# A change to a kernel

A Trainium2 kernel in raw Bass. Each change is traced through the code before it is run; then its result is given, and at the end why.

## The inputs

From the reference program:

~~~python
D_MODEL = 1024
BATCH = 1
SEQ = 256
DEPTH = 1
D_PLE = 256
M_HEADS = 4
M_QK = 128
M_V = 256
M_WIDTH = M_HEADS * M_V
M_CHUNK = 64
CONV_W = 4
A_HEADS = 8
A_DH = 64
A_WIDTH = A_HEADS * A_DH
IDX_HEADS = 8
IDX_DH = 64
TOPK_MAX = 256
Q_BLOCK = 128
REL_BUCKETS = 32
REL_MAX_DIST = 128
D_MIX = M_WIDTH + A_WIDTH
EPS = 1e-6
PROJ_SIZES = [
    M_HEADS * M_QK,
    M_HEADS * M_QK,
    M_WIDTH,
    M_WIDTH,
    M_WIDTH,
    2 * M_HEADS,
    A_WIDTH,
    A_WIDTH,
    A_WIDTH,
    A_WIDTH,
    IDX_HEADS * IDX_DH,
    IDX_DH,
    IDX_HEADS,
]
PROJ_TOTAL = int(sum(PROJ_SIZES))
SPLIT_POINTS = [int(v) for v in np.cumsum(PROJ_SIZES)[:-1]]
DEPTH_2 = 2
N_MIXERS = 4
GATHER_CHUNK = 16
MAX_POS_OFFSET = 4096
MLA_HEADS = 8
MLA_NOPE = 128
MLA_ROPE = 64
MLA_V = 128
MLA_Q_RANK = 256
MLA_KV_RANK = 256
ROPE_BASE = 10000.0
MOBA_HEADS = 8
MOBA_HD = 128
MOBA_BLOCK = 256
MOBA_TOPK = 3
NSA_HEADS = 8
NSA_GROUPS = 2
NSA_HD = 128
NSA_CMP_LEN = 32
NSA_CMP_STRIDE = 16
def setup_inputs(seed=0):
    out = dict(first_inputs(seed))
    for name, value in second_inputs(seed + 1).items():
        if name != "x":
            out[name + "_2"] = value
    return out
def setup_inputs(seed=0):
    import zlib
    import numpy as np
    out = dict(_drawn_inputs(seed))
    spreads = {}
    factors = {'ffn_conv_b_2': 8.0, 'mla_q_norm_2': 8.0, 'mla_kv_norm_2': 8.0}
    for name, (base, spread) in spreads.items():
        noise = np.random.default_rng([zlib.crc32(name.encode()), seed]).standard_normal(out[name].shape)
        drawn = base * np.exp(spread * noise) if base else spread * noise
        out[name] = __import__('jax').numpy.asarray(drawn.astype(out[name].dtype))
    for name, factor in factors.items():
        out[name] = (out[name] * factor).astype(out[name].dtype)
    return out
~~~

## The kernel

This version passes the check below. Parts that the changes do not touch are left out, as marked.

~~~python
import numpy as np
import concourse.bass as bass
from concourse import mybir
from contextlib import ExitStack
BIG = 1e30
COLS = [("norm_in", 8), ("conv_w", 32), ("fconv_w", 132), ("fconv_b", 44), ("q_norm", 2), ("kv_norm", 2),
        ("mod_b", 96), ("c", 8), ("b_gate", 2), ("inv_freq", 1), ("sign", 1), ("nf", 8), ("ln", 64)]
CONSTS = [("ident", 128), ("ones", 256), ("cm", 256), ("cmT", 256)]
def spans(table):
    out, at = {}, 0
    for name, n in table:
        out[name] = (at, at + n)
# ... lines 13 to 28 left out
    def put(self, i):
        if i >= 0:
            self.free.append(i)
# ... lines 32 to 71 left out
def order():
    steps = []
    def add(*step):
        steps.append(step)
    bank, raw, part, wk = Turn(8), Turn(7), Turn(4), Turn(3)
# ... lines 77 to 95 left out
    class Stream:
        soon, share, turn, still = [], POOL_PART[0], 0.0, False
        at, lows, ready, tasks, loads = 0, 0, [], [], []
# ... lines 99 to 130 left out
        def done(self, p):
            if p[0] not in lost:
                part.put(p[0])
            self.step(1.0)
# ... lines 135 to 183 left out
        for cb in range(blocks):
# ... lines 185 to 201 left out
    def transposed(tag, nk, kind, ks=None, apart=False, filled=()):
# ... lines 203 to 244 left out
    for _ in range(3):
# ... lines 246 to 400 left out
    def attention(task, per, finish, may=lambda h: True):
        lag, n = 3, 16
        ps, pts, outs = {}, {}, {}
# ... lines 404 to 436 left out
        for _ in attention("dsa", 2, fin_dsa):
# ... lines 438 to 511 left out
    def gain(tag, name, off, bias):
        for n in range(1 + bias):
            g = load(("row", name, off + n * 1024))
            add("gain", tag, n, g)
            free_raw(g)
            yield
# ... lines 518 to 552 stand in the diff
        def second(u, ends):
            g = held.pop(0)
# ... lines 555 to 567 stand in the diff
                for e in range(2):
                    w = W.next(f"ffn_o{i}", 2 * u + e)
                    for t in range(2):
                        for cb in range(2):
                            o = outs[t][cb]
                            add("fo", i, u, t, e, cb, w, g, o, prior("bank", o), False, t == 1 and cb == 1)
                    W.done(w[1])
            gp.put(g[0])
        for u in range(11):
            if i and u == 8:
                final.extend([load(("row", "ln", 6144)), load(("row", "ln", 7168))])
            def eva(j, b):
# ... lines 580 to 582 left out
                W.soon.append(lambda: add("gelu", i, u, s))
            def evb(j, b):
# ... lines 585 to 587 left out
                held.append(g)
# ... lines 589 to 594 left out
    gn[0] = W.beside(gain("g0", "norm_final", 0, False), 0.7)
# ... lines 596 to 634 left out
    proj_a("ot0", 8, "mla_o", 0, 2, lambda t, cb, b: resid(0, 0, t, cb, b), True, with_heads(0, mt))
    mla_end = ("fill", *bank_last(steps))
    add("ln_fin", 0, 0, 1, 512)
# ... lines 638 to 640 left out
    gn[0] = W.beside(gain("g1", "ln", 0, True), 0.7)
# ... lines 642 to 648 left out
    add("ln_fin", 1, 0, 1, 512)
# ... lines 650 to 652 left out
    gn[0] = W.beside(gain("g2", "ln", 2048, True), 0.7)
# ... lines 654 to 658 left out
    proj_a("ot1", 8, "moba_o", 0, 2, lambda t, cb, b: resid(0, 1, t, cb, b), True, with_heads(1, moba))
    moba_end = ("fill", *bank_last(steps))
    add("ln_fin", 0, 1, 1, 512)
    mod[1] = MOD_PACE[6]
    modulated(1, 1)
# ... lines 664 to 672 stand in the diff
class Dry:
    def op(self, *args, **kw):
        return self
    wait_ge = then_inc = dma_start = matmul = transpose = activation = copy = memset = reciprocal = op
    tensor_tensor = tensor_scalar = scalar_tensor_tensor = tensor_copy = tensor_reduce = tensor_tensor_scan = op
    max = match_replace = bn_stats = bn_aggr = op
def build(nc, D, out):
    f32, f32r, i32 = mybir.dt.float32, mybir.dt.float32r, mybir.dt.int32
    ALU, ACT, AX = mybir.AluOpType, mybir.ActivationFunctionType, mybir.AxisListType
    MUL, ADD, SUB, MAX, MIN = ALU.mult, ALU.add, ALU.subtract, ALU.max, ALU.min
    ctx = ExitStack()
    with ctx:
# ... lines 685 to 690 left out
        ps = [ctx.enter_context(nc.psum_tensor(f"ps{i}", [128, 512], f32))[:, :] for i in range(8)]
        cst = sb("cst", NCONST)
        cols = sb("cols", NCOL)
        X = sb("X", 2048)[:, :].rearrange("p (t n) -> p t n", t=2)
        XTr = sb("XT", 4096, f32r)
# ... lines 696 to 701 left out
        wk = [sb(f"wk{i}", 512)[:, :] for i in range(3)]
# ... lines 703 to 745 left out
        raw = [ring_t[:, i * 1024:(i + 1) * 1024] for i in range(7)]
# ... lines 747 to 758 left out
        XT, MX, PT2, CT, OT = halves(XTr, 0, 8), halves(ra, 0, 12), halves(ra, 6144, 2), halves(ra, 0, 4), \
# ... lines 760 to 765 left out
        nmx, smx, fs, st, mv2, cs4 = tiny(16), tiny(16), tiny(4), tiny(24), tiny(8), tiny(4)
# ... lines 767 to 797 left out
        def column(tag, k):
            if tag == "u":
                return K("norm_in", k), None, ("cols",)
            if tag == "cq":
                return (K("q_norm", k) if k < 2 else K("kv_norm", k - 2)), None, None
            i, which = int(tag[1]), int(tag[2])
            m = MC[i]
            a, s = (24, 16) if which else (8, 0)
            return m[:, a + k:a + k + 1], m[:, s + k:s + k + 1], ("mod", i, 4 if which else 1)
# ... lines 807 to 819 left out
        def done(e, *key, also=(), by=1):
            name = f"{key[0]}_{e}"
            if name not in sems:
                sems[name] = ctx.enter_context(nc.semaphore("s_" + name))
            counts[name] = counts.get(name, 0) + by
            for k in (key, *also):
                assert dry[0] and k not in values or values.get(k) == (sems[name], counts[name]), k
                values[k] = sems[name], counts[name]
            return sems[name], by
        def new(e, *keys):
            got = []
            for k in keys:
                if isinstance(k, list):
                    got += new(e, *k)
                elif k is not None and not dry[0]:
                    sem, value = values[k]
                    if seen[e].get(sem.name, 0) < value:
                        seen[e][sem.name] = value
                        got.append((sem, value))
            return got
        def tensor(pe):
# ... lines 841 to 844 left out
            for kind, *a in steps:
                if kind == "tr":
                    tag, k, ts, b, before = a
                    for i in range(2):
                        for t in ts:
                            src, event = source(tag, t, k + i)
# ... lines 851 to 905 left out
                elif kind == "fo":
# ... lines 907 to 910 left out
                    c, cs = slice(e_ * 256 + t * 128, e_ * 256 + (t + 1) * 128), slice(cb * 512, (cb + 1) * 512)
# ... lines 912 to 1031 left out
                elif kind == "pv":
# ... lines 1033 to 1036 left out
                    for j in range(t + 1):
                        if task == "dsa":
                            l, event = av[:, j, h * 64:(h + 1) * 64], ("av", j)
                        else:
                            l, event = vv[:, j, h * 128:(h + 1) * 128], ("v", int(task == "moba"), j, h // 4)
                        for e in new("P", ("tp", task, i), event, before):
# ... lines 1043 to 1049 left out
        def vector(ve):
            def taps(o_of, b, s, src, scale, n_taps, first, topic, key, freed):
                events = [first, first]
                for tap in range(n_taps - 2, -1, -1):
                    sh = n_taps - 1 - tap
                    for q in range(2):
                        o = o_of(q)
                        for e in new("V", events[q]):
                            ve.wait_ge(*e)
                        ve.scalar_tensor_tensor(o[:, sh:256], src[:, q * 256:(q + 1) * 256 - sh], scale(tap, q),
                                                o[:, sh:256], MUL, ADD).then_inc(
                            *done("V", topic, *key, tap, q, also=freed if tap == 0 and q == 1 else []))
                        events[q] = (topic, *key, tap, q)
            ve.memset(half_neg, -0.5).then_inc(*done("V", "half"))
            for kind, *a in steps:
                if kind == "zero":
                    ve.memset(zero, 0.0).then_inc(*done("V", "zero"))
                elif kind == "hi" and a[5] == "V":
                    u, slot, p, before, n, _ = a
                    for e in new("V", ("ld", *slot), before):
                        ve.wait_ge(*e)
                    ve.tensor_copy(parts[p[0]][:, 0:n], raw[slot[0]][:, 0:n]).then_inc(*done("V", "hi", u))
                elif kind == "lo" and a[4] == "V":
# ... lines 1073 to 1076 left out
                    ve.tensor_tensor(w[:, 1024:1024 + n], raw[slot[0]][:, 0:n], w[:, 0:n].bitcast(f32), SUB).then_inc(
                        *done("V", "lo", u, also=[("raw", *slot)]))
                elif kind == "rms1":
# ... lines 1080 to 1086 left out
                    ve.tensor_scalar(Y[:, t, 0:512], X[:, t, 0:512], ss[:, t:t + 1], None, MUL).then_inc(
                        *done("V", "rms1", t, 0))
                elif kind == "xt_s":
                    tag, k, b = a
                    d, k0 = split_of(tag)
                    for i in range(2):
                        scale, _, event = column(tag, k + i)
                        for e in new("V", ("xt_hi", tag, k, 0), ("xt_hi", tag, k, 1), event):
                            ve.wait_ge(*e)
                        ve.scalar_tensor_tensor(d[1][k + i], ps[b[0]][:, i * 256:(i + 1) * 256], scale,
                                                d[0][k + i].bitcast(f32), MUL, SUB).then_inc(
                            *done("V", "xt", tag, k + i, also=[("bank", *b)] if i else []))
                elif kind == "xt_hl":
                    tag, k, b = a
                    d, k0 = split_of(tag)
                    q = (k0 + k) // 2
                    for e in new("V", ("xt_hi", tag, k)):
                        ve.wait_ge(*e)
                    ve.tensor_tensor(d[3][q], ps[b[0]], d[2][q].bitcast(f32), SUB).then_inc(
                        *done("V", "xt", tag, k, also=[("xt", tag, k + 1), ("bank", *b)]))
                elif kind == "xt_m" and a[1] != 6:
                    tag, k, b, s, before = a
                    for i in range(2):
                        scale, shift, event = column(tag, k + i)
                        for e in new("V", ("tr", tag, k), before, event):
# ... lines 1112 to 1119 stand in the diff
                    ve.tensor_tensor(XT[3][k // 2], wk[s[0]], XT[2][k // 2].bitcast(f32), SUB).then_inc(
                        *done("V", "xt", tag, k, also=[("xt", tag, k + 1), ("wk", *s)]))
                elif kind == "cact":
                    for e in new("V", ("cact_t",)):
                        ve.wait_ge(*e)
                    ve.scalar_tensor_tensor(cact, cact, 1.0, K("c", 0, 8), ADD, MUL).then_inc(*done("V", "cact", 0))
# ... lines 1126 to 1129 left out
                elif kind == "mod_v":
                    i, m, k, s, before = a
                    x = acc[m % 2]
                    for e in new("V", ("ld", *s), before if k == 0 else ("mod_v", i, m, k - 1)):
                        ve.wait_ge(*e)
                    if k == 0:
                        ins = ve.tensor_scalar(x, raw[s[0]], cactr[:, 0:1], None, MUL)
                    else:
                        ins = ve.scalar_tensor_tensor(x, raw[s[0]], cactr[:, 32 * k:32 * k + 1], x, MUL, ADD)
                    ins.then_inc(*done("V", "mod_v", i, m, k, also=[("raw", *s)]))
                elif kind in ("mod_pe", "mod_pv"):
                    i, m, cb, b, _, br = a
                    r, cs = 0 if m == 2 else 1, slice(cb * 512, (cb + 1) * 512)
                    if br is not None:
                        for e in new("V", ("mod_pe", i, m, cb), ("ld", *br), ("r2", r) if i else None):
                            ve.wait_ge(*e)
                        ve.tensor_tensor(R2[:, r, cs], ps[b[0]], raw[br[0]][:, cs], ADD).then_inc(
                            *done("V", "mod_ev", i, m, cb,
                                  also=[("bank", *b)] + ([("raw", *br), ("mod", i, m)] if cb else [])))
# ... lines 1149 to 1157 left out
                        ve.tensor_tensor(o_, x, b_, ADD).then_inc(*done("V", "mod_ev", i, m, 0, also=[("bank", *b)]))
# ... lines 1159 to 1164 left out
                    ve.tensor_scalar(a_, a_, 1.0, None, ADD).then_inc(*done("V", "mod_c", i, m, 0))
# ... lines 1166 to 1171 left out
                        ve.tensor_tensor(o_, a_, b_, MUL).then_inc(*done("V", "mod_c", i, m, 1))
                        for e in new("V", ("mod_c", i, m, 1)):
                            ve.wait_ge(*e)
                        ve.tensor_tensor(s_, s_, o_, ADD).then_inc(*done("V", "mod_c", i, m, 2))
                        for e in new("V", ("mod_c", i, m, 2)):
                            ve.wait_ge(*e)
                    ve.tensor_tensor(a_, a_, g_, MUL).then_inc(*done("V", "mod_c", i, m, 3, also=[("mod", i, m)]))
# ... lines 1179 to 1182 left out
                    ve.tensor_copy(grow, ps[b[0]][0:8, 0:384]).then_inc(*done("V", "grow", also=[("bank", *b)]))
# ... lines 1184 to 1193 left out
                elif kind == "gate":
# ... lines 1195 to 1198 left out
                        ve.scalar_tensor_tensor(BC, FS, -1.0, FS, MUL, MAX).then_inc(*done("V", "gate", 0))
# ... lines 1200 to 1202 left out
                        ve.tensor_scalar(BC, BC, 1.0, None, ADD).then_inc(*done("V", "gate", 2, 0))
                        for e in new("V", ("gate", 0)):
                            ve.wait_ge(*e)
                        ve.tensor_scalar(FS, FS, 0.0, None, MIN).then_inc(*done("V", "gate", 2, 1))
                    elif n == 4:
                        for e in new("V", ("gate", 3), ("gate", 2, 1)):
                            ve.wait_ge(*e)
                        ve.tensor_tensor(FS, FS, BC, SUB).then_inc(*done("V", "gate", 4, 0))
# ... lines 1211 to 1214 left out
                    elif n == 5:
                        for e in new("V", ("gate", 4, 1), ("gev", 2)):
                            ve.wait_ge(*e)
                        ve.tensor_tensor(ARr, ARr, BC, SUB).then_inc(*done("V", "gate", 5, 0))
                        for e in new("V", ("gate", 5, 0)):
                            ve.wait_ge(*e)
                        ve.tensor_tensor_scan(MR, ARr, ARr, 0.0, MAX, MAX).then_inc(*done("V", "gate", 5, 1))
# ... lines 1222 to 1224 left out
                        ve.tensor_scalar(NM, MR, -1.0, None, MUL).then_inc(*done("V", "gate", 6, 0))
                        for e in new("V", ("gate", 6, 0)):
                            ve.wait_ge(*e)
                        ve.tensor_tensor(MR, MR, BC, ADD).then_inc(*done("V", "gate", 6, 1))
# ... lines 1229 to 1257 left out
                    ve.tensor_scalar(s1, s0, -2e38, -BIG, ALU.is_ge, MUL).then_inc(*done("V", "ix_f", t))
# ... lines 1259 to 1283 left out
                    ve.tensor_copy(av[:, t, :], ps[b[0]]).then_inc(*done("V", "av", t, also=[("bank", *b)]))
# ... lines 1285 to 1288 left out
                    ve.tensor_copy(acol, ps[b[0]][:, 8:16]).then_inc(*done("V", "ml_ac", also=[("bank", *b)]))
# ... lines 1290 to 1306 left out
                    ve.tensor_scalar(o, ps[b[0]][:, 256:257], -1.0, None, MUL).then_inc(*done("V", "ml_d", h, t, 0))
# ... lines 1308 to 1344 left out
                    ve.tensor_reduce(nmx[:, i:i + 1], p, AX.X, MAX, negate=True).then_inc(*done("V", "nmx", task, i))
# ... lines 1346 to 1353 left out
                    ve.tensor_scalar(p, p, smx[:, i:i + 1], None, MUL).then_inc(*done("V", "norm", task, i, 1))
# ... lines 1355 to 1374 left out
                    ve.tensor_scalar(hss, hss, 16.0 / 256, 16e-6, MUL, ADD).then_inc(*done("V", "ml_ms"))
# ... lines 1376 to 1405 left out
                    ve.tensor_tensor(o, o, ps[b[0]], ADD).then_inc(*done("V", "wo", t, cb, also=[("bank", *b)]))
                elif kind == "pt2":
                    for e in new("V", ("pt2_hi",)):
                        ve.wait_ge(*e)
                    ve.tensor_tensor(PT2[3][0], pT, PT2[2][0].bitcast(f32), SUB).then_inc(*done("V", "pt2"))
                elif kind == "tab":
# ... lines 1412 to 1418 left out
                        ve.tensor_copy(posf, posi[:, 0:258]).then_inc(*done("V", "posf"))
# ... lines 1420 to 1431 left out
                        ve.tensor_scalar(kk, ang, 1.0 / TWO_PI, 0.25 * q, MUL, ADD).then_inc(*done("V", "tab_k", q, 0))
                        for e in new("V", ("tab_k", q, 0)):
                            ve.wait_ge(*e)
                        ve.tensor_scalar(kk, kk, MAGIC, None, ADD).then_inc(*done("V", "tab_k", q, 1))
                        for e in new("V", ("tab_k", q, 1)):
                            ve.wait_ge(*e)
                        ve.tensor_scalar(kk, kk, -MAGIC, None, ADD).then_inc(*done("V", "tab_k", q, 2))
                        continue
                    tab, src, event = cosT if q else sinT, ang, ("tab_k", q, 2)
                    for c, cc in enumerate((C1, C2, TWO_PI - C1 - C2)):
# ... lines 1442 to 1445 left out
                        src, event = tab, ("tab_r", q, c)
                    if q:
                        for e in new("V", event):
                            ve.wait_ge(*e)
                        ve.tensor_scalar(tab, tab, TWO_PI / 4, None, ADD).then_inc(*done("V", "tab_r", q, 3))
                        event = ("tab_r", q, 3)
                    for e in new("V", event):
                        ve.wait_ge(*e)
                    ve.tensor_scalar(tab, tab, 3.1415925, -3.1415925, MIN, MAX).then_inc(*done("V", "tab_c", q))
                elif kind == "dist":
# ... lines 1456 to 1459 left out
                    ve.tensor_scalar(o, posf[:, 0:256], posf[:, 256 + t:257 + t], None, SUB).then_inc(
# ... lines 1461 to 1463 left out
                    ve.scalar_tensor_tensor(o, o, -1.0, o, MUL, MAX).then_inc(*done("V", "dist_d", t, 1))
                    for e in new("V", ("dist_d", t, 1)):
                        ve.wait_ge(*e)
                    ve.tensor_tensor(o[:, 0:n], o[:, 0:n], C("cm", 256 - n, 256), SUB).then_inc(*done("V", "dist", t))
                elif kind == "ev_gate":
                    t, cb, b, s, _ = a
                    cs = slice(cb * 512, (cb + 1) * 512)
                    for e in new("V", ("gate_t", t, cb), ("ple", t, cb)):
                        ve.wait_ge(*e)
                    ve.scalar_tensor_tensor(wk[s[0]], wk[s[0]], 1.0, PL[:, t, cs], ADD, MUL).then_inc(
# ... lines 1474 to 1476 left out
                    ve.scalar_tensor_tensor(X[:, t, cs], wk[s[0]], 0.5, X[:, t, cs], MUL, ADD).then_inc(
# ... lines 1478 to 1483 left out
                    ve.tensor_tensor(f0, f0, fs[:, 2 * t + 1:2 * t + 2], ADD).then_inc(*done("V", "rms2_m", t, 0))
                    for e in new("V", ("rms2_m", t, 0)):
                        ve.wait_ge(*e)
                    ve.tensor_scalar(f0, f0, 1.0 / 1024, 1e-6, MUL, ADD).then_inc(*done("V", "rms2_m", t, 1))
                elif kind == "rms2_x":
# ... lines 1489 to 1491 left out
                    ve.tensor_scalar(X[:, t, 0:512], X[:, t, 0:512], fs[:, 2 * t:2 * t + 1], None, MUL).then_inc(
                        *done("V", "rms2_x", t, 0))
                elif kind == "gain":
                    tag, n, g = a
                    x = {"g0": "m00", "g1": "m01", "g2": "m10", "g3": "m11"}[tag]
                    for e in new("V", [("xt", x, k) for k in range(8)], ("gain_a", tag, n),
                                 ("gain", tag, n - 1, 0) if n else None):
                        ve.wait_ge(*e)
                    ve.tensor_tensor(X[:, 0, :], X[:, 0, :], raw[g[0]], ADD if n else MUL).then_inc(
                        *done("V", "gain", tag, n, 0))
                elif kind == "res_m":
                    r, i, t, cb, b, s, before = a
                    for e in new("V", ("fill", *b), ("mod", i, 5 if r else 2), before):
                        ve.wait_ge(*e)
# ... lines 1506 to 1513 stand in the diff
                        ve.wait_ge(*e)
                    ve.tensor_tensor(x, x, wk[s[0]], ADD).then_inc(*done("V", "res_a", r, i, t, cb, also=[("wk", *s)]))
                elif kind == "res_s":
                    r, i, t, cb = a
                    for e in new("V", ("res_a", r, i, t, cb)):
                        ve.wait_ge(*e)
                    ve.bn_stats(st[:, (2 * t + cb) * 6:(2 * t + cb) * 6 + 6], X[:, t, cb * 512:(cb + 1) * 512]).then_inc(
                        *done("V", "res_s", r, i, t, cb))
                elif kind == "res_z":
                    r, i, t = a
                    m = mv2[:, t * 4:t * 4 + 4]
                    for e in new("V", ("res_s", r, i, t, 0), ("res_s", r, i, t, 1)):
                        ve.wait_ge(*e)
                    ve.bn_aggr(m[:, 0:2], grid(st[:, t * 12:(t + 1) * 12], 2)).then_inc(*done("V", "res_v", r, i, t, 0))
                    for e in new("V", ("res_v", r, i, t, 0)):
                        ve.wait_ge(*e)
                    ve.tensor_scalar(m[:, 2:3], m[:, 1:2], 1.0, 1e-5, MUL, ADD).then_inc(*done("V", "res_v", r, i, t, 1))
                elif kind == "ln_fin":
                    r, i, t, cut = a
                    m = mv2[:, t * 4:t * 4 + 4]
                    for e in new("V", ("res_z", r, i, t)):
# ... lines 1535 to 1539 left out
                    ve.tensor_scalar(X[:, t, 0:cut], X[:, t, 0:cut], m[:, 2:3], m[:, 3:4], MUL, ADD).then_inc(
                        *done("V", "ln", r, i, t, 0))
# ... lines 1542 to 1581 left out
                    taps(lambda q: wk[s[0]][:, q * 256:(q + 1) * 256], b, s, ps[b[0]],
                         lambda tap, q: K("fconv_w", i * 66 + 22 * tap + 2 * u + q), 3, [("ffn_3", i, u)],
                         "ffn_a", (i, u), [("bank", *b)])
                elif kind == "ffn_g":
                    i, u, b, s, g, _ = a
                    for e in new("V", ("fill", *b), ("gelu", i, u)):
# ... lines 1588 to 1602 stand in the diff
                    u, slot, p, before, n, _ = a
                    for e in new("A", ("ld", *slot), before):
                        ac.wait_ge(*e)
                    ac.copy(parts[p[0]][:, 0:n], raw[slot[0]][:, 0:n]).then_inc(*done("A", "hi", u))
                elif kind == "rms1":
                    t, = a
                    for e in new("A", ("x", t)):
                        ac.wait_ge(*e)
                    ac.activation(Y[:, t, :], X[:, t, :], ACT.Square, accum_out=ss[:, t:t + 1]).then_inc(
# ... lines 1612 to 1614 left out
                    ac.activation(Y[:, t, 512:1024], X[:, t, 512:1024], ACT.Copy, scale=ss[:, t:t + 1]).then_inc(
                        *done("A", "rms1", t, 1))
                elif kind == "xt_s":
                    tag, k, b = a
                    d, k0 = split_of(tag)
                    for i in range(2):
                        scale, _, event = column(tag, k + i)
                        for e in new("A", ("tr", tag, k), event):
                            ac.wait_ge(*e)
                        ac.activation(d[0][k + i], ps[b[0]][:, i * 256:(i + 1) * 256], ACT.Copy, scale=scale).then_inc(
                            *done("A", "xt_hi", tag, k, i))
                elif kind == "xt_hl":
                    tag, k, b = a
                    d, k0 = split_of(tag)
                    for e in new("A", ("tr", tag, k)):
                        ac.wait_ge(*e)
                    ac.copy(d[2][(k0 + k) // 2], ps[b[0]]).then_inc(*done("A", "xt_hi", tag, k))
                elif kind == "xt_m":
                    tag, k, b, s, before = a
                    if k == 6:
                        for i in range(2):
                            scale, shift, event = column(tag, k + i)
                            for e in new("A", ("tr", tag, k), before, event):
                                ac.wait_ge(*e)
                            ins = ac.activation(wk[s[0]][:, i * 256:(i + 1) * 256],
# ... lines 1640 to 1645 stand in the diff
                elif kind == "cact":
                    for e in new("A", ("cols",)):
                        ac.wait_ge(*e)
                    ac.activation(cact, K("c", 0, 8), ACT.Tanh, scale=0.5).then_inc(*done("A", "cact_t"))
                elif kind == "mod_sum":
# ... lines 1651 to 1653 left out
                    ac.copy(msum[m % 2], ps[b[0]][:, 0:256]).then_inc(*done("A", "mod_sum", i, m, also=[("bank", *b)]))
# ... lines 1655 to 1664 left out
                elif kind == "gev":
# ... lines 1666 to 1668 left out
                    ac.activation(wk[s[0]][64:72, 0:256], ps[b[0]][64:72, 0:256], ACT.Copy, scale=8.0 ** -0.5).then_inc(
# ... lines 1670 to 1679 left out
                elif kind == "iw":
# ... lines 1681 to 1683 left out
                    ac.copy(iw, ps[b[0]][:, 0:16]).then_inc(*done("A", "iw", also=[("bank", *b)]))
                elif kind == "ix_s":
# ... lines 1686 to 1689 left out
                    ac.activation(wk[s[0]][:, 0:2 * n], ps[b[0]][:, 0:2 * n], ACT.Relu, scale=0.125).then_inc(
                        *done("A", "ix_r", t, g, also=[("bank", *b)]))
                elif kind == "conv":
                    j, b, s, before = a
                    for i in range(2):
                        for e in new("A", ("fill", *b), before, ("cols",)):
                            ac.wait_ge(*e)
                        ac.activation(wq[s[0]][:, i * 256:(i + 1) * 256], ps[b[0]][:, i * 256:(i + 1) * 256], ACT.Copy,
                                      scale=K("conv_w", 24 + j + i)).then_inc(*done("A", "conv_3", j, i))
                elif kind == "silu_t":
# ... lines 1700 to 1702 left out
                    ac.activation(wq[th[0]], wq[s[0]], ACT.Tanh, scale=0.5).then_inc(*done("A", "silu_t", j))
                elif kind == "ev_mv" and a[3] == "A":
# ... lines 1705 to 1707 left out
                    ac.copy(mv[:, t, 2 * cb:2 * cb + 2, 0:256], grid(ps[b[0]], 2)).then_inc(
                        *done("A", "mv", t, cb, also=[("bank", *b)]))
                elif kind == "ev_av" and a[2] == "A":
# ... lines 1711 to 1713 left out
                    ac.copy(av[:, t, :], ps[b[0]]).then_inc(*done("A", "av", t, also=[("bank", *b)]))
                elif kind == "ml_cols":
# ... lines 1716 to 1718 left out
                    ac.activation(em, ps[b[0]][:, 0:8], ACT.Exp, scale=-1.0).then_inc(*done("A", "ml_em"))
# ... lines 1720 to 1725 left out
                elif kind == "ml_o":
# ... lines 1727 to 1731 left out
                    ac.activation(o, ps[b[0]][:, 0:256], ACT.Copy, scale=rdn[:, i:i + 1]).then_inc(
# ... lines 1733 to 1737 left out
                elif kind == "ev_aqk":
# ... lines 1739 to 1741 left out
                    ac.activation(aqk[:, j:j + 2, :], grid(ps[b[0]], 2), ACT.Copy,
                                  scale=0.125 if j < 4 else 1.0).then_inc(
                        *done("A", "aqk", j, also=[("aqk", j + 1), ("bank", *b)]))
                elif kind == "ev_az":
# ... lines 1746 to 1748 left out
                    ac.activation(azT[:, j:j + 2, :], grid(ps[b[0]], 2), ACT.Tanh, scale=0.5).then_inc(
                        *done("A", "az_t", j))
                elif kind == "sc":
# ... lines 1752 to 1755 left out
                    ac.activation(p, p, ACT.Exp, bias=nmx[:, i:i + 1], accum_out=smx[:, i:i + 1]).then_inc(
# ... lines 1757 to 1825 left out
                elif kind == "ln_fin":
# ... lines 1827 to 1830 left out
                    ac.activation(X[:, t, cut:1024], X[:, t, cut:1024], ACT.Identity, bias=m[:, 3:4],
                                  scale=m[:, 2:3]).then_inc(*done("A", "ln", r, i, t, 1))
# ... lines 1833 to 1840 left out
                elif kind == "ev_k" and a[3] == "A":
# ... lines 1842 to 1844 left out
                    ac.copy(kT[:, h:h + 2, :], grid(ps[b[0]], 2)).then_inc(
                        *done("A", "k", i, h, also=[("k", i, h + 1), ("bank", *b)]))
                elif kind == "ev_v" and a[4] == "A":
# ... lines 1848 to 1850 left out
                    ac.copy(vv[:, t, cb * 512:(cb + 1) * 512], ps[b[0]]).then_inc(
                        *done("A", "v", i, t, cb, also=[("bank", *b)]))
                elif kind == "ev_q" and a[2] == "A":
# ... lines 1854 to 1856 left out
                    ac.copy(qT[:, h:h + 2, :], grid(ps[b[0]], 2)).then_inc(
                        *done("A", "q", 0, h, also=[("q", 0, h + 1), ("bank", *b)]))
                elif kind == "ev_q3":
# ... lines 1860 to 1862 left out
                    ac.activation(qT[:, h:h + 2, :], grid(ps[b[0]], 2), ACT.Copy, scale=128.0 ** -0.5).then_inc(
                        *done("A", "q", 1, h, also=[("q", 1, h + 1), ("bank", *b)]))
                elif kind == "ffn_a":
                    i, u, b, s, before = a
                    for q in range(2):
                        for e in new("A", ("fill", *b), before, ("cols",)):
                            ac.wait_ge(*e)
                        ins = ac.activation(wk[s[0]][:, q * 256:(q + 1) * 256], ps[b[0]][:, q * 256:(q + 1) * 256],
                                            ACT.Identity, bias=K("fconv_b", i * 22 + 2 * u + q),
                                            scale=K("fconv_w", i * 66 + 44 + 2 * u + q))
# ... lines 1873 to 1878 left out
                elif kind == "ffn_g":
# ... lines 1880 to 1882 left out
                    ac.copy(gp[g[0]][:, 0:512], wk[s[0]]).then_inc(*done("A", "ffn_hi", i, u))
        def pool(po):
            for kind, *a in steps:
                if kind == "hi" and a[5] == "G":
                    u, slot, p, before, n, _ = a
                    for e in new("G", ("ld", *slot), before):
                        po.wait_ge(*e)
                    po.tensor_copy(parts[p[0]][:, 0:n], raw[slot[0]][:, 0:n]).then_inc(*done("G", "hi", u))
                elif kind == "lo" and a[4] == "G":
                    u, slot, p, n, _ = a
                    for e in new("G", ("hi", u)):
                        po.wait_ge(*e)
                    w = parts[p[0]]
                    po.tensor_tensor(w[:, 1024:1024 + n], raw[slot[0]][:, 0:n], w[:, 0:n].bitcast(f32), SUB).then_inc(
                        *done("G", "lo", u, also=[("raw", *slot)]))
                elif kind == "rms1":
                    t, = a
                    for e in new("G", ("rms1_ms", t), ("half",)):
                        po.wait_ge(*e)
                    po.tensor_tensor(ss[:, t:t + 1], ss[:, t:t + 1], half_neg[:, 0:1], ALU.pow).then_inc(
                        *done("G", "rms1_rs", t))
                elif kind == "xt_lo" and a[1] == 4:
                    tag, k, s = a
                    for e in new("G", ("xt_hi", tag, k)):
                        po.wait_ge(*e)
                    po.tensor_tensor(XT[3][k // 2], wk[s[0]], XT[2][k // 2].bitcast(f32), SUB).then_inc(
                        *done("G", "xt", tag, k, also=[("xt", tag, k + 1), ("wk", *s)]))
                elif kind == "grow":
                    for e in new("G", ("grow",)):
                        po.wait_ge(*e)
                    po.dma_start(gscr, grow).then_inc(*done("G", "tg", by=16))
                elif kind == "tb":
                    for e in new("G", ("tg",)):
                        po.wait_ge(*e)
                    po.dma_start(TB.bitcast(f32), bass.AP(gscr.tensor, 0, [[1, 128], [384, 8], [1, 256]])
                                 ).then_inc(*done("G", "tb", by=16))
                elif kind == "one":
                    for t in range(2):
                        for e in new("G", ("silu", 6)):
                            po.wait_ge(*e)
                        po.memset(mv[:, t, :, 256:257], 1.0).then_inc(*done("G", "one", t))
                elif kind == "ml_rs":
                    for e in new("G", ("ml_ms",), ("half",)):
                        po.wait_ge(*e)
                    po.tensor_tensor(hss, hss, half_neg[:, 0:8], ALU.pow).then_inc(*done("G", "ml_rs"))
                elif kind == "rms2_r":
                    t, = a
                    f0 = fs[:, 2 * t:2 * t + 1]
                    for e in new("G", ("rms2_m", t, 1), ("half",)):
                        po.wait_ge(*e)
                    po.tensor_tensor(f0, f0, half_neg[:, 0:1], ALU.pow).then_inc(*done("G", "rms2_r", t))
                elif kind == "gain":
                    tag, n, g = a
                    x = {"g0": "m00", "g1": "m01", "g2": "m10", "g3": "m11"}[tag]
                    for e in new("G", [("xt", x, k) for k in range(8)], ("gain_a", tag, n), ("gain", tag, n, 0),
                                 ("gain", tag, n - 1, 1) if n else None):
# ... lines 1939 to 1951 stand in the diff
                    for e in new("G", ("res_v", r, i, t, 1), ("half",)):
                        po.wait_ge(*e)
                    po.tensor_tensor(m[:, 2:3], m[:, 2:3], half_neg[:, 0:1], ALU.pow).then_inc(
                        *done("G", "res_z", r, i, t))
                elif kind == "ev_cq":
                    t = a[0]
                    for e in new("G", ("cq_ms", t), ("half",)):
                        po.wait_ge(*e)
                    po.tensor_tensor(cs4[:, 2 * t:2 * t + 2], cs4[:, 2 * t:2 * t + 2], half_neg[:, 0:2],
                                     ALU.pow).then_inc(*done("G", "cq_rs", t))
                elif kind == "rope":
                    key, b, s, _ = a
                    for e in new("G", ("rope_m", key, 0), ("rope_m", key, 1)):
                        po.wait_ge(*e)
                    po.tensor_tensor(kr if key == "kr" else qr[:, key, :], wk[s[0]][:, 0:256], wk[s[0]][:, 256:512],
                                     ADD).then_inc(*done("G", "rope", key, also=[("wk", *s)]))
                elif kind == "ffn_g":
                    i, u, b, s, g, _ = a
                    for e in new("G", ("ffn_hi", i, u)):
# ... lines 1971 to 1985 stand in the diff
                if kind == "in_a":
                    sp.dma_start(X[:, 0, :], xsrc[0]).then_inc(*done("S", "x0", also=[("x", 0)], by=16))
                    sp.dma_start(cst[:, 0:128], D["consts"][:, 0:128]).then_inc(*done("S", "cst", by=16))
                    sp.dma_start(X[:, 1, :], xsrc[1]).then_inc(*done("S", "x1", also=[("x", 1)], by=16))
                    sp.dma_start(cols[:, :], D["cols"]).then_inc(*done("S", "cols", by=16))
                elif kind == "in_b":
                    sp.dma_start(cst[:, 128:NCONST], D["consts"][:, 128:NCONST]).then_inc(*done("S", "cst2", by=16))
                elif kind == "in_c":
                    for e in new("S", ("tr", "u", 6)):
                        sp.wait_ge(*e)
                    sp.dma_start(relb[0:32, :], D["rel_bias"]).then_inc(*done("S", "misc", 0, by=16))
                    sp.dma_start(posi[:, 0:256], bass.AP(D["pos_r"].tensor, 0, [[0, 128], [1, 256]])).then_inc(
                        *done("S", "misc", 1, by=16))
                    sp.dma_start(posi[:, 256:258], D["pos_c"]).then_inc(*done("S", "misc", 2, by=16))
                    sp.dma_start(onehot, D["onehot"]).then_inc(*done("S", "misc", 3, by=16))
                    sp.dma_start(sel, D["sel"]).then_inc(*done("S", "misc", 4, by=16))
                    sp.dma_start(anti, D["anti"]).then_inc(*done("S", "misc", 5, by=16))
                    sp.dma_start(grid(pT, 2), D["pT"].rearrange("(k p) n -> p k n", k=2)).then_inc(
                        *done("S", "misc", by=16))
                elif kind == "load":
                    slot, before, (name, *at), n = a
                    also = [("ld", *slot)]
                    if name != "row":
# ... lines 2009 to 2027 stand in the diff
        dry[0] = False
        counts.clear()
        block = ctx.enter_context(nc.Block())
        block.sync(sync)
        block.gpsimd(pool)
# ... lines 2033 to 2037 left out
    def put(name, a):
        c[:a.shape[0], CONST_AT[name][0]:CONST_AT[name][0] + a.shape[1]] = a
# ... lines 2040 to 2078 left out
    def put(name, m):
        c[:m.shape[0], COL_AT[name][0]:COL_AT[name][0] + m.shape[1]] = m
# ... lines 2081 to 2105 left out
    for at, m in ((0, mif[:, 0:4]), (32, mif[:, 4:8]), (64, iw)):
# ... lines 2107 to 2153 left out
~~~

## The check

Each version is built for the chip and then run in the instruction-level simulator with its race detector on. The run must end, and the outputs must be finite and agree with the reference within bounds. A version can fail by a data race, a semaphore race, a deadlock, NaN or inf, wrong values, a read of memory that it has not written, or a refusal by the build. The simulator fills memory that was never written with NaN and refuses most reads of bytes that still belong to an earlier tile. The race detector takes semaphore waits and drains, with what follows from them, as order. Queue order serves between TensorE's matmuls and transposes, except in the row-tile case below; on another engine it does not order a compute instruction's write after an earlier compute instruction's read, whatever the distance. It also counts as data races, when nothing orders them, two engines on one PSUM bank and 32-partition quadrant, reads included; two matmuls from different row tiles of one tiling mode into one bank and quadrant; and two Pool instructions in which different Q7 cores both read or both write the same 16 partitions, the cores being counted from each operand's start partition. A wait on an engine's compute instruction covers its earlier compute instructions. Most reads of SBUF or PSUM bytes last written under another tensor's name are refused, padding included.

## Change 1, to the kernel above

~~~diff
--- before.py
+++ after.py
@@ -518,35 +518,28 @@
             yield
     gn = [None]
     final = []
+    def finals(t):
+        for cb in range(2):
+            add("out_g", t, cb, final[0])
+        for cb in range(2):
+            add("out", t, cb, final[1])
     def resid(r, i, t, cb, b):
         W.finish(gn[0])
         until(i, 5 if r else 2)
         s = wk.get()
         add("res_m", r, i, t, cb, b, s, prior("wk", s))
-        if t == 1 and cb == 1:
-            add("ln_fin", r, i, 0, 512)
-            if final:
-                add("out", "G", 0, 512, 1024, final)
         if i == 0 and t == 1 and cb == 1:
             have.add(("r2", r))
-        if cb == 0 and r == 0:
-            add("res_a", r, i, t, cb, s, "V")
-            wk.put(s[0])
-            add("res_s", r, i, t, cb)
-        elif cb == 0:
-            add("res_a", r, i, t, cb, s, "G")
-            later.append(s)
-        else:
-            add("res_a", r, i, t, cb, s, "V")
-            wk.put(s[0])
-            add("res_s", r, i, t, cb)
-            if r:
-                wk.put(later.pop(0)[0])
-                add("res_s", r, i, t, 0)
+        if t == 1 and cb == (0 if r else 1):
+            if final:
+                finals(0)
+            else:
+                add("ln_fin", r, i, 0, 512)
+        add("res_a", r, i, t, cb, s)
+        wk.put(s[0])
+        add("res_s", r, i, t, cb)
+        if cb:
             add("res_z", r, i, t)
-            if t and final:
-                add("out", "V", 0, 0, 512, final)
-    later = []
     def ffn(i):
         outs = [[bank.get() for _ in range(2)] for _ in range(2)]
         held, hold = [], {}
@@ -555,13 +548,12 @@
             W.still = ends
             if ends:
                 got = [W.next(f"ffn_o{i}", 2 * u + e) for e in range(2)]
-                for t, e in ((0, 0), (0, 1), (1, 0), (1, 1)):
-                    for cb in range(2):
-                        o = outs[t][cb]
+                for t, cb in ((0, 0), (0, 1), (1, 0), (1, 1)):
+                    o = outs[t][cb]
+                    for e in range(2):
                         add("fo", i, u, t, e, cb, got[e], g, o, prior("bank", o), e == 1, t == 1)
-                        if e == 1:
-                            resid(1, i, t, cb, o)
-                            bank.put(o[0])
+                    resid(1, i, t, cb, o)
+                    bank.put(o[0])
                 for w in got:
                     W.done(w[1])
             else:
@@ -664,9 +656,7 @@
     gn[0] = W.beside(gain("g3", "ln", 4096, True), 0.7)
     more_part(moba_end)
     ffn(1)
-    add("ln_fin", 1, 1, 1, 704)
-    add("out", "G", 1, 704, 1024, final)
-    add("out", "V", 1, 0, 704, final)
+    finals(1)
     return steps, extra_end
 def bank_last(steps):
     return next(s[6] for s in reversed(steps) if s[0] == "row")
@@ -1112,8 +1102,15 @@
                             ve.wait_ge(*e)
                         ins = ve.tensor_scalar(wk[s[0]][:, i * 256:(i + 1) * 256], ps[b[0]][:, i * 256:(i + 1) * 256],
                                                scale, shift, MUL, ADD)
-                    ins.then_inc(*done("V", "xt_f", tag, k, also=[("bank", *b)]))
-                elif kind == "xt_lo" and a[1] != 4:
+                        if i or k == 0:
+                            ins.then_inc(*done("V", "xt_f", tag, k + (i if k == 0 else 0), also=[("bank", *b)] if i else []))
+                    if k == 0:
+                        for i in range(2):
+                            for e in new("V", ("xt_hi", tag, 0, i)):
+                                ve.wait_ge(*e)
+                            ve.tensor_tensor(XT[1][i], wk[s[0]][:, i * 256:(i + 1) * 256], XT[0][i].bitcast(f32),
+                                             SUB).then_inc(*done("V", "xt", tag, i, also=[("wk", *s)] if i else []))
+                elif kind == "xt_lo" and a[1] in (2, 6):
                     tag, k, s = a
                     for e in new("V", ("xt_hi", tag, k)):
                         ve.wait_ge(*e)
@@ -1506,8 +1503,8 @@
                     ve.tensor_tensor(wk[s[0]], ps[b[0]], R2[:, r, cb * 512:(cb + 1) * 512], MUL).then_inc(
                         *done("V", "res_m", r, i, t, cb,
                               also=[("bank", *b)] + ([("r2", r)] if (i, t, cb) == (0, 1, 1) else [])))
-                elif kind == "res_a" and a[5] == "V":
-                    r, i, t, cb, s, _ = a
+                elif kind == "res_a":
+                    r, i, t, cb, s = a
                     x = X[:, t, cb * 512:(cb + 1) * 512]
                     tag, n = (("g0", 0), ("g1", 1), ("g2", 1), ("g3", 1))[2 * i + r]
                     for e in new("V", ("res_m", r, i, t, cb), ("gain", tag, n, t)):
@@ -1588,15 +1585,20 @@
                         ve.wait_ge(*e)
                     ve.tensor_tensor(wk[s[0]], wk[s[0]], ps[b[0]], MUL).then_inc(
                         *done("V", "ffn_g", i, u, also=[("bank", *b)]))
-                elif kind == "out" and a[0] == "V":
-                    _, t, c0, c1, (g, bb) = a
-                    x = X[:, t, c0:c1]
-                    for e in new("V", ("ln", 1, 1, t, 0), ("ln", 1, 1, t, 1), ("final", 0)):
-                        ve.wait_ge(*e)
-                    ve.tensor_tensor(x, x, raw[g[0]][:, c0:c1], MUL).then_inc(*done("V", "out_m", t, c0))
-                    for e in new("V", ("out_m", t, c0), ("final", 1)):
-                        ve.wait_ge(*e)
-                    ve.tensor_tensor(x, x, raw[bb[0]][:, c0:c1], ADD).then_inc(*done("V", "out", t, c0))
+                elif kind == "out_g":
+                    t, cb, g = a
+                    x, cs = X[:, t, cb * 512:(cb + 1) * 512], slice(cb * 512, (cb + 1) * 512)
+                    for e in new("V", ("res_v", 1, 1, t, 0), ("ld", *g)):
+                        ve.wait_ge(*e)
+                    ve.scalar_tensor_tensor(x, x, mv2[:, t * 4:t * 4 + 1], raw[g[0]][:, cs], SUB, MUL).then_inc(
+                        *done("V", "out_g", t, cb))
+                elif kind == "out":
+                    t, cb, g = a
+                    x, cs = X[:, t, cb * 512:(cb + 1) * 512], slice(cb * 512, (cb + 1) * 512)
+                    for e in new("V", ("res_z", 1, 1, t), ("out_g", t, cb), ("ld", *g)):
+                        ve.wait_ge(*e)
+                    ve.scalar_tensor_tensor(x, x, mv2[:, t * 4 + 2:t * 4 + 3], raw[g[0]][:, cs], MUL, ADD).then_inc(
+                        *done("V", "out", t, cb))
         def scalar(ac):
             for kind, *a in steps:
                 if kind == "hi" and a[5] == "A":
@@ -1640,6 +1642,13 @@
                                                 ps[b[0]][:, i * 256:(i + 1) * 256], ACT.Identity, bias=shift,
                                                 scale=scale)
                         ins.then_inc(*done("A", "xt_f", tag, k, also=[("bank", *b)]))
+                    if k == 0:
+                        for i in range(2):
+                            for e in new("A", ("xt_f", tag, i)):
+                                ac.wait_ge(*e)
+                            ac.copy(XT[0][i], wk[s[0]][:, i * 256:(i + 1) * 256]).then_inc(
+                                *done("A", "xt_hi", tag, 0, i))
+                        continue
                     for e in new("A", ("xt_f", tag, k)):
                         ac.wait_ge(*e)
                     ac.copy(XT[2][k // 2], wk[s[0]]).then_inc(*done("A", "xt_hi", tag, k))
@@ -1939,13 +1948,6 @@
                         po.wait_ge(*e)
                     po.tensor_tensor(X[:, 1, :], X[:, 1, :], raw[g[0]], ADD if n else MUL).then_inc(
                         *done("G", "gain", tag, n, 1, also=[("raw", *g)]))
-                elif kind == "res_a" and a[5] == "G":
-                    r, i, t, cb, s, _ = a
-                    x = X[:, t, cb * 512:(cb + 1) * 512]
-                    tag, n = (("g0", 0), ("g1", 1), ("g2", 1), ("g3", 1))[2 * i + r]
-                    for e in new("G", ("res_m", r, i, t, cb), ("gain", tag, n, t)):
-                        po.wait_ge(*e)
-                    po.tensor_tensor(x, x, wk[s[0]], ADD).then_inc(*done("G", "res_a", r, i, t, cb, also=[("wk", *s)]))
                 elif kind == "res_z":
                     r, i, t = a
                     m = mv2[:, t * 4:t * 4 + 4]
@@ -1971,15 +1973,6 @@
                         po.wait_ge(*e)
                     po.tensor_tensor(gp[g[0]][:, 512:1024], wk[s[0]], gp[g[0]][:, 0:512].bitcast(f32), SUB).then_inc(
                         *done("G", "ffn_lo", i, u, also=[("wk", *s)]))
-                elif kind == "out" and a[0] == "G":
-                    _, t, c0, c1, (g, bb) = a
-                    x = X[:, t, c0:c1]
-                    for e in new("G", ("ln", 1, 1, t, 0), ("ln", 1, 1, t, 1), ("final", 0)):
-                        po.wait_ge(*e)
-                    po.tensor_tensor(x, x, raw[g[0]][:, c0:c1], MUL).then_inc(*done("G", "out_m", t, c0))
-                    for e in new("G", ("out_m", t, c0), ("final", 1)):
-                        po.wait_ge(*e)
-                    po.tensor_tensor(x, x, raw[bb[0]][:, c0:c1], ADD).then_inc(*done("G", "out", t, c0))
         def sync(sp):
             xsrc = D["x"].rearrange("(t p) n -> t p n", t=2)
             for kind, *a in steps:
@@ -2009,19 +2002,17 @@
                         src = D[name][at[0]][:, 0:n]
                     else:
                         src = bass.AP(D[at[0]].tensor, at[1], [[0, 128], [1, n]])
-                        if at[0] == "ln" and at[1] >= 6144:
-                            also.append(("final", at[1] // 1024 - 6))
                     for e in new("S", before):
                         sp.wait_ge(*e)
                     sp.dma_start(raw[slot[0]][:, 0:n], src).then_inc(
                         *done("S", f"w{slot[0]}", slot[1], also=also, by=16))
                 elif kind == "out":
-                    _, t, c0, c1, _ = a
-                    for e in new("S", ("out", t, c0)):
+                    t, cb, _ = a
+                    for e in new("S", ("out", t, cb)):
                         sp.wait_ge(*e)
-                    sp.dma_start(out[t * 128:(t + 1) * 128, c0:c1], X[:, t, c0:c1]).then_inc(
-                        *done("S", "sent", t, c0, by=16))
-            for e in new("S", ("sent", 1, 0)):
+                    cs = slice(cb * 512, (cb + 1) * 512)
+                    sp.dma_start(out[t * 128:(t + 1) * 128, cs], X[:, t, cs]).then_inc(*done("S", "sent", t, cb, by=16))
+            for e in new("S", ("sent", 1, 1)):
                 sp.wait_ge(*e)
         for program in (tensor, vector, scalar, pool, sync):
             program(Dry())
~~~

### Trace

1. The hunks, in order.
 - `finals(t)` is new: two `out_g` steps, then two `out` steps.
 - `resid` puts every `res_a` on Vector, returns its `wk` slot at once, and moves row 0's finish forward to t=1, cb=0 when r=1.
 - The closing `fo` loop runs e innermost.
 - The end of the order becomes `finals(1)`.
 - Vector's `xt_m` for k=0 signals each half and makes the low parts itself; `xt_lo` on Vector shrinks to k in (2, 6).
 - Vector's `res_a` loses its engine field, and `out_g` and `out` fuse the normalisation with gain and bias.
 - Scalar makes two high copies for k=0 and continues.
 - Pool loses `res_a` and `out`.
 - SP drops the `final` keys and sends 512-column pieces.

2. `xt_m` keys.
 For k=0, i=0 posts `("xt_f", tag, 0)` and i=1 posts `("xt_f", tag, 1)` with the bank. For k=2, `if i or k == 0` fires at i=1 only and posts `("xt_f", tag, 2)` with the bank, as before. For k=6 Scalar posts it. The keys 0, 1, 2, 4 and 6 are distinct, so the duplicate assertion in `done` is not met. The bank increment sits on Vector's second read, and Scalar reads `wk`, not PSUM, for k=0; no bank pairing arises.

3. Does anything still produce or expect the old k=0 low part?
 Vector takes `a[1] in (2, 6)` and Pool takes `a[1] == 4`, so a k=0 `xt_lo` step emits nothing. `("xt", tag, 0)` and `("xt", tag, 1)` come from the two new subtractions, and `("wk", *s)` from the second. Each key is written once. The old key `("xt_hi", tag, 0)` no longer exists; its printed waiters are the `xt_lo` branches, which no longer run for k=0. Any waiter in the left-out TensorE lines cannot be seen.

4. Order inside k=0.
 Vector writes `wk` half 0 and Scalar waits `("xt_f", tag, 0)` before `ac.copy(XT[0][0], ...)`. Vector waits `("xt_hi", tag, 0, 0)` before reading both `wk` and `XT[0][0]`. That chain also orders Vector's own read after its write, which matters because the Trainium skill says the per-instruction drain does not make a same-engine read after write safe. Half 1 repeats this with index 1. Meanwhile Vector's write of columns 256:512 and Scalar's read of 0:256 are disjoint.
 Reuse of `XT`: Scalar's copy follows `xt_f`, which follows Vector's wait on `("tr", tag, k)`, the same chain as for the earlier pair copy. The low write on Vector sits behind that same wait.

5. Can Vector block for ever inside that step?
 It waits for Scalar's copies in the same step; Scalar waits for `xt_f` increments that Vector has already issued in front of its wait. Scalar's older work belongs to earlier steps, whose Vector parts also stand earlier in Vector's queue. No cycle appears in the printed order. The views `XT[0][i]` and `XT[1][i]` have the form that `xt_s` already uses as `d[0][k + i]` and `d[1][k + i]`, with k0 zero here.

6. `resid` by hand for ffn(1): calls come as (0,0), (0,1), (1,0), (1,1).
 (0,0): `res_m`, `res_a`, `res_s`. (0,1): the same, then `res_z` for t=0. (1,0): `res_m`, then `finals(0)`, then `res_a` and `res_s`. (1,1): these and `res_z` for t=1; afterwards `finals(1)`. So `res_z(1,1,0)` is a step before `out` for row 0. `final` was filled at u == 8, before the closing u = 10 work. In ffn(0) `final` is empty, so `ln_fin` for t=0 is added at (1,0), again after `res_z`. For r=0 the trigger stays at (1,1), as formerly.

7. `res_a` moved from Pool.
 Which waits went with the removed block? `("res_m", ...)` and `("gain", tag, n, t)`; the Vector branch has both. For t=1 the gain comes from Pool, and that event is still waited for. `W.finish(gn[0])` puts all gain steps in front. The Vector branch also posts `("wk", *s)`, so putting the slot at once is matched by its event. `res_s` waits for `res_a`, and `res_z` waits for both halves.

8. The final arithmetic.
 `out_g` computes (x − mean)·gain, with mean from `mv2[:, t * 4]`, after `("res_v", 1, 1, t, 0)`. `out` computes that times `mv2[:, t * 4 + 2]` plus bias, after `("res_z", 1, 1, t)`, Pool's power −0.5. This equals the layer norm with gain and bias. Operands are fp32 SBUF tensors starting at partition 0, with a [P, 1] scalar, legal for Vector.
 Is the in-place write of X after `bn_stats`? `bn_aggr` was issued after waits on both `res_s` events, so Vector has already waited for those reads. `out` waits for `out_g` of the same piece. Scalar no longer touches X for this norm, since `ln_fin` 1,1 is gone.

9. The gain and bias rows.
 `also = [("ld", *slot)]` gives the load event for every row, so dropping `("final", n)` loses nothing: `out_g` waits for `final[0]`'s load, `out` for `final[1]`'s. Neither slot is freed in the printed lines.

10. SP. Each `out` DMA waits `("out", t, cb)`. The `sent_S` semaphore gets four increments of 16, and the only wait is for `("sent", 1, 1)`, value 64. The Trainium skill warns that an intermediate shared DMA count does not identify completed data; 64 is the whole total, so it covers all four. The key exists from `finals(1)`.

11. The closing `fo` loop.
 Each output bank still takes e=0 then e=1, and the stop flag is e == 1 before its `resid`. The four outputs have four banks, so interleaving does not mix accumulation groups, and Vector reads one bank while TensorE fills another. The last flag is still `t == 1`; how the release of `got[e]` is marked is in left-out lines. For each e, cb=1 at t=1 is still the last use, in both orders. The parts return through `W.done` after the loop.

12. Removed name `later` is used only in the replaced printed lines. Pool's `res_z` branch remains, so `half_neg` and the power stay in place. Pieces 0:512 and 512:1024 cover both rows completely.

13. Weighing: no printed line gives a race, a cycle or a wrong formula. The riskiest new access is Vector's low-part read of `XT[0][i]`, closed by `for e in new("V", ("xt_hi", tag, 0, i))`. The remaining doubt is the hidden `fo` release and hidden users of old keys. The forecast is a pass.

Verdict before the run: it passes the check (chance of passing: 85 in 100).

### Result

The version passed the check.

## Why change 1 passed

A near version failed with a data race:

~~~text
PsumBankConflict: PSUM bank conflict (core 0): DVE READ(ps6) and the earlier Activation READ(ps6) both use PSUM bank 6, partitions 0-31, and nothing orders them: the earlier instruction is Activation instruction #223 and engine DVE is only synchronized with Activation instructions through #221.
Prior Instruction I-1508 : ACT Activation wait:S[s_mod_c_V]>=2 out=[dt.float32r@XT_set:[[4096, 128], [1, 256]]] in=[dt.float32@ps6_set:[[512, 128], [1, 256]], dt.float32@small_set+26:[[512, 128], [1, 1]], dt.float32@small_set+34:[[512, 128], [1, 1]], 0] func=ActivationFunctionType.Identity  update:S[s_xt_hi_A]++1
[cut]
~~~

From that version to this one (the hunks that bear on the fault; 2 others are left out):

~~~diff
--- before.py
+++ after.py
@@ -1105,14 +1103,13 @@
                         ins = ve.tensor_scalar(wk[s[0]][:, i * 256:(i + 1) * 256], ps[b[0]][:, i * 256:(i + 1) * 256],
                                                scale, shift, MUL, ADD)
-                    ins.then_inc(*done("V", "xt_f", tag, k, also=[("bank", *b)] if k == 4 else []))
-                elif kind == "xt_lo" and a[1] < 4:
-                    tag, k, s = a
-                    for i in range(2):
-                        for e in new("V", ("xt_hi", tag, k, i), ("xt_f", tag, k)):
-                            ve.wait_ge(*e)
-                        ve.tensor_tensor(XT[1][k + i], wk[s[0]][:, i * 256:(i + 1) * 256], XT[0][k + i].bitcast(f32),
-                                         SUB).then_inc(
-                            *done("V", "xt", tag, k + i, also=[("wk", *s), ("bank", *bank_of[tag, k])] if i else []))
-                elif kind == "xt_lo" and a[1] != 4:
+                        if i or k == 0:
+                            ins.then_inc(*done("V", "xt_f", tag, k + (i if k == 0 else 0), also=[("bank", *b)] if i else []))
+                    if k == 0:
+                        for i in range(2):
+                            for e in new("V", ("xt_hi", tag, 0, i)):
+                                ve.wait_ge(*e)
+                            ve.tensor_tensor(XT[1][i], wk[s[0]][:, i * 256:(i + 1) * 256], XT[0][i].bitcast(f32),
+                                             SUB).then_inc(*done("V", "xt", tag, i, also=[("wk", *s)] if i else []))
+                elif kind == "xt_lo" and a[1] in (2, 6):
                     tag, k, s = a
                     for e in new("V", ("xt_hi", tag, k)):
@@ -1635,12 +1632,4 @@
                         ac.wait_ge(*e)
                     ac.copy(d[2][(k0 + k) // 2], ps[b[0]]).then_inc(*done("A", "xt_hi", tag, k))
-                elif kind == "xt_m" and a[1] < 4:
-                    tag, k, b, s, before = a
-                    for i in range(2):
-                        scale, shift, event = column(tag, k + i)
-                        for e in new("A", ("tr", tag, k), event):
-                            ac.wait_ge(*e)
-                        ac.activation(XT[0][k + i], ps[b[0]][:, i * 256:(i + 1) * 256], ACT.Identity, bias=shift,
-                                      scale=scale).then_inc(*done("A", "xt_hi", tag, k, i))
                 elif kind == "xt_m":
                     tag, k, b, s, before = a
@@ -1654,4 +1643,11 @@
                                                 scale=scale)
                         ins.then_inc(*done("A", "xt_f", tag, k, also=[("bank", *b)]))
+                    if k == 0:
+                        for i in range(2):
+                            for e in new("A", ("xt_f", tag, i)):
+                                ac.wait_ge(*e)
+                            ac.copy(XT[0][i], wk[s[0]][:, i * 256:(i + 1) * 256]).then_inc(
+                                *done("A", "xt_hi", tag, 0, i))
+                        continue
                     for e in new("A", ("xt_f", tag, k)):
                         ac.wait_ge(*e)
~~~

The place most easily broken is the k=0 transpose bank, which has two interested engines. Here only Vector reads it: `ve.tensor_scalar(wk[s[0]]..., ps[b[0]]...)`. Scalar waits `("xt_f", tag, i)` and copies `wk[s[0]]` into `XT[0][i]`; Vector waits `("xt_hi", tag, 0, i)` before subtracting. The bank is released with Vector's second read.

In the near version, for `a[1] < 4`, Scalar ran `ac.activation(XT[0][k + i], ps[b[0]]..., ACT.Identity, bias=shift, scale=scale)` after only `("tr", tag, k)` and the column event. Vector read the same `ps[b[0]]` with no wait on that activation. Its later `xt_lo` waits and the delayed bank release protected the next user, not these two reads. The message fits: I-1508 is an Identity activation from ps6 to XT, updating `s_xt_hi_A`, and DVE's ps6 read had synchronized with Activation only through #221, not #223. The DVE instruction is not printed; it is likely that `tensor_scalar`.

The deciding rule is in the check's statement and the message: two engines on one PSUM bank and quadrant conflict, reads included. The Trainium skill's PSUM page agrees, reporting ScalarE-read against VectorE-read as a measured collision.

On a chip. No chip run of this version is shown, and a pass in the simulator leaves that open.

The trace in hindsight. The forecast was right. Step 2 decided it: "Scalar reads `wk`, not PSUM, for k=0" is what separates this version from the near one at k=0, where the printed activation stands, and step 4 closes the handoff through `wk`. Recounted: the `xt_f` keys 0, 1, 2, 4, 6 are distinct; four output DMAs of 16 give 64; the closing calls run (0,0), (0,1), (1,0), (1,1). Step 13 named the `XT[0][i]` read as riskiest, while the near run broke on the bank that step 2 had closed. Step 3 left unseen `xt_hi` waiters open, step 5 assumed `k0` zero from an unprinted `split_of`, and step 11 left the `fo` release unseen; the pass settles for the checker the doubts about hidden users and release.

To carry over. When a PSUM evacuation is split between Scalar and Vector, check that their reads of the one bank are ordered or that one engine reads PSUM and hands the value on through SBUF; a wait on the shared TensorE producer does not order the two readers.
